# A change to a kernel

A Trainium2 kernel in raw Bass. Each change is traced through the code before it is run; then its result is given, and at the end why.

## The inputs

From the reference program:

~~~python
D_MODEL = 1024
BATCH = 1
SEQ = 512
DEPTH = 1
DEC_BATCH = 8
DEC_SEQ = 1
PAST_LEN = 2048
PAGE_SIZE = 128
D_MIX = 2 * D_MODEL
D_ATTN = D_MIX // 2
D_SSM = D_MIX - D_ATTN
MLA_HEADS = 8
QK_NOPE = 128
QK_ROPE = 64
V_HEAD = D_ATTN // MLA_HEADS
Q_RANK = 384
KV_RANK = 256
ROPE_THETA = 10000.0
SOFTMAX_SCALE = (QK_NOPE + QK_ROPE) ** -0.5
SSD_HEADDIM = 64
SSD_HEADS = D_SSM // SSD_HEADDIM
SSD_GROUPS = 2
HEADS_PER_GROUP = SSD_HEADS // SSD_GROUPS
D_STATE = 128
CONV_W = 4
CONV_DIM = D_SSM + 2 * SSD_GROUPS * D_STATE
CHUNK = 128
Q_BLOCK = 128
EPS = 1e-6
NEG_BIG = -1e30
SPLIT_POINTS = (Q_RANK,
                Q_RANK + KV_RANK,
                Q_RANK + KV_RANK + QK_ROPE,
                Q_RANK + KV_RANK + QK_ROPE + D_ATTN,
                Q_RANK + KV_RANK + QK_ROPE + D_ATTN + D_SSM,
                Q_RANK + KV_RANK + QK_ROPE + D_ATTN + D_SSM + CONV_DIM)
D_IN_PROJ = SPLIT_POINTS[-1] + SSD_HEADS
kernel_name = 'hymba_mla_ssd_decode_step'
~~~

The reference program's inputs, by name, type and shape:

~~~text
x_prompt: float32 [1, 512, 1024]
x_sample: float32 [8, 1, 1024]
cache_ckv: float32 [1, 160, 128, 256]
cache_krope: float32 [1, 160, 128, 64]
state_conv: float32 [1, 8, 3, 1536]
state_ssm: float32 [1, 8, 16, 64, 128]
page_table: int32 [8, 16]
norm_pre: float32 [1, 1024]
w_in: float32 [1, 1024, 4304]
q_a_norm: float32 [1, 384]
w_q_b: float32 [1, 384, 1536]
kv_a_norm: float32 [1, 256]
w_uk: float32 [1, 256, 8, 128]
w_uv: float32 [1, 256, 8, 128]
conv_w: float32 [1, 4, 1536]
conv_b: float32 [1, 1536]
dt_bias: float32 [1, 16]
a_log: float32 [1, 16]
d_skip: float32 [1, 16]
ssm_norm: float32 [1, 1024]
w_out: float32 [1, 2048, 1024]
norm_post: float32 [1, 1024]
~~~

## The kernel

This version passes the check below. Parts that the changes do not touch are left out, as marked.

~~~python
import concourse.bass as bass
from concourse import mybir
from contextlib import ExitStack
F = mybir.dt.float32
R = mybir.dt.float32r
I32 = mybir.dt.int32
ALU = mybir.AluOpType
ACT = mybir.ActivationFunctionType
AX = mybir.AxisListType
P = 128
D = 1024
NT, NB = 512, 8
TT = NT + NB
HALF = TT // 2
KD = D // P
H, NOPE, ROPE, VH = 8, 128, 64, 128
QR, KVR = 384, 256
SH, HD, GR, NS = 16, 64, 2, 128
CH, NCH = 128, 4
XT = 12
# ... lines 21 to 24 left out
EPS = 1e-6
NEG = -1e30
# ... lines 27 to 33 stand in the diff
    UNIT0.append(_u)
# ... lines 35 to 40 stand in the diff
C_PRE, C_QA, C_KV, C_CW, C_CB, C_D, C_SN, C_PN = 0, 8, 11, 13, 61, 73, 81, 89
NCOL = 97
M_ID, M_ONE, M_TRI, M_MQ, M_ML = range(5)
T_E0, T_E1, T_RQ, T_RK = range(4)
NORM_TILES = [8, 3, 2, 4, 4, 16]
NORM_WIDTH = [D, QR, KVR, 512, 512, D]
# ... lines 47 to 68 stand in the diff
for _i, _it in enumerate(ITEMS[:NIN]):
    if _it[0] == "in" and TILES[_it[1]][0] in "zx":
        (ZT if TILES[_it[1]][0] == "z" else XI)[TILES[_it[1]][1]] = _i
TB = TT * 4
A_, B_, C_, D_, K_ = 0, 16 * TB, 32 * TB, 44 * TB, 56 * TB
F_ = K_ + 4 * TB
G_ = F_ + 24576
H_ = G_ + 36864
def build(nc, a):
    ctx = ExitStack()
    BASE = (nc.sbuf_base + 63) // 64 * 64
    def at(name, shape, dt, off):
        return nc.alloc_sbuf_tensor_at(name, shape, dt, offset=BASE + off).ap()
    def sem(name):
        return ctx.enter_context(nc.semaphore(name))
    xw_hi = at("xw_hi", [P, KD, TT], R, A_)
    xw_lo = at("xw_lo", [P, KD, TT], R, A_ + 8 * TB)
# ... lines 86 to 92 stand in the diff
    sinT = at("sinT", [P, TT], F, B_ + 5 * TB)
    r_q = at("r_q", [P, TT], F, B_ + 6 * TB)
# ... lines 95 to 97 left out
    sel = at("sel", [NB, GR, P], F, B_ + 10 * TB)
# ... lines 99 to 104 left out
    xbc = at("xbc", [P, XT, TT], F, C_)
# ... lines 106 to 109 left out
    mixlo_s = at("mixlo_s", [P, 8, TT], R, C_)
# ... lines 111 to 114 left out
    mixlo_a = at("mixlo_a", [P, 8, TT], R, D_)
    outp = at("outp", [P, 8, TT], F, D_ + 8 * TB)
    ckv = at("ckv", [P, 2, TT], F, K_)
    krz = [at("krz0", [P, TT], F, K_ + 2 * TB), at("krz1", [P, TT], F, K_ + 3 * TB)]
    w_raw = [at(f"w_raw{s}", [P, 1024], F, F_ + 4096 * s) for s in range(2)]
# ... lines 120 to 139 left out
    r_pre = at("r_pre", [P, TT], F, H_)
    xres_u = at("xres_u", [P, TT], F, H_ + TB)
    u = [at("u0", [P, TT], F, H_ + TB), at("u1", [P, TT], F, H_ + 2 * TB)]
    sq = [at("sq0", [P, TT], F, H_ + 3 * TB), at("sq1", [P, TT], F, H_ + 4 * TB)]
    xdte = [at("xdte0", [P, 512], F, H_ + 3 * TB), at("xdte1", [P, 512], F, H_ + 4 * TB)]
    sqs = at("sqs", [P, TT], F, H_ + 5 * TB)
# ... lines 146 to 150 left out
    for name, shape in (("cm", [P, 5, P]), ("cols", [P, NCOL]), ("rows", [P, 2, SH]), ("qlp", [P, 2, NB, 32]),
# ... lines 152 to 170 left out
        if name == "qru":
            ys = at("ys", [P, 8, NB], F, o)
            gs = at("gs", [P, 8, NB], F, o + 256)
            gq = at("gq", [P, 8, NB], F, o + 512)
            zs = at("zs", [P, 8, NB], F, o + 512)
            gsum = at("gsum", [P, GR, NB], F, o + 768)
# ... lines 177 to 180 left out
    cm, cols, rows, qlp, qrl, qru = (small[k] for k in ("cm", "cols", "rows", "qlp", "qrl", "qru"))
    ckbc, olT, xlast, dtt, acum, toend, ealast = (small[k] for k in ("ckbc", "olT", "xlast", "dtt", "acum", "toend", "ealast"))
    nmh, alpha, rs, lsum, epsc, nmx, rsum = (small[k] for k in ("nmh", "alpha", "rs", "lsum", "epsc", "nmx", "rsum"))
    ident_r = at("ident_r", [P, P], R, CM_ + 4 * P * M_MQ)
    mask_r = at("mask_r", [P, P], R, CM_ + 4 * P * M_ML)
    def col(c):
        return cols[:, c:c + 1]
    pm = ctx.enter_context(nc.psum_tensor("pm", [P, 4, 512], F))
    px = ctx.enter_context(nc.psum_tensor("px", [P, 4, 512], F))
# ... lines 190 to 194 left out
    s_wl = [sem(f"w_loaded{s}") for s in range(4)]
# ... lines 196 to 201 left out
    s_ea, s_bcs = [sem(f"ea_loaded{s}") for s in range(2)], [sem(f"bcs_loaded{s}") for s in range(2)]
    s_ssm, s_xr, s_cv = sem("final_state_stored"), sem("x_reloaded"), sem("conv_tail_stored")
# ... lines 204 to 210 stand in the diff
    a_xhi, a_whi, a_sq, a_rt = sem("xw_hi_done"), sem("w_hi_done"), sem("squares_done"), sem("roots_done")
    a_qhi, a_dt, a_silu, a_tap = sem("qn_hi_done"), sem("dt_exp_done"), sem("silu_done"), sem("conv_tap_done")
# ... lines 213 to 215 left out
    a_v, a_p, a_ring = sem("v_copied"), sem("probs_done"), sem("ring_read")
    v_xlo, v_wlo, v_r, v_ev = sem("xw_lo_done"), sem("w_lo_done"), sem("norm_factor_done"), sem("projection_out")
# ... lines 218 to 221 left out
                                       sem("o_lat_read"))
# ... lines 223 to 232 stand in the diff
    v_scaled, g_scaled, g_fin = sem("out_scaled"), sem("last_out_scaled"), sem("last_out_done")
    p_tot, g_xe, v_gs, v_sn = sem("group_total"), sem("x_to_end_done"), sem("sample_gated"), sem("sample_normed")
    g_sqg, v_gm = sem("group_squares_added"), sem("ssm_normed")
# ... lines 236 to 240 left out
    halves = [slice(0, HALF), slice(HALF, TT)]
    def slot(i):
        return i % 2 if i < NIN else (i - NIN + 2) % 4
    def loaded(i):
# ... lines 245 to 252 stand in the diff
        return 1 + RING_AT[use] % 2
    def steps(i, r=None):
        return [n for n, (item, k) in enumerate(SLOT) if item == i and r in (None, k // 8)]
    def sums(i, r):
        return [n for n, (item, k) in enumerate(VSLOT) if item == i and k // 8 == r]
# ... lines 258 to 263 left out
    def _(sp):
        def load_item(i):
            it, s = ITEMS[i], slot(i)
            if i >= NIN + 4:
                sp.wait_ge(v_wlo, i - 3)
            elif i >= NIN + 2:
                sp.wait_ge(p_o, 4 * H)
            elif i >= NIN:
                sp.wait_ge(p_y, 8)
            elif i >= 2:
                sp.wait_ge(v_wlo, i - 1)
            if it[0] == "in":
                sp.dma_start(w_raw[s], a["w_in"][it[1]]).then_inc(s_wl[s], 16)
# ... lines 277 to 283 stand in the diff
                sp.wait_ge(p_pn, n - 3)
# ... lines 285 to 289 left out
        for k in range(4):
            sp.dma_start(xraw[:, 2 * k:2 * k + 2, :], a["xT"][:, 2 * k:2 * k + 2, :]).then_inc(s_x[k], 16)
            if k < 2:
                load_item(k)
        sp.dma_start(cm, a["cm"]).then_inc(s_const, 16)
# ... lines 295 to 331 left out
        def load_uk(h):
            if h >= 2:
                sp.wait_ge(p_ring, RING_AT["k", h - 2] + 1)
            sp.dma_start(w_uk[:, h % 2], a["w_uk"][:, h]).then_inc(s_ukl[h % 2], 16)
        def load_state(b):
            sp.dma_start(hring[b], a["ssm_state"][b]).then_inc(s_hl[b], 16)
        def load_bcs(b):
            if b >= 2:
                sp.wait_ge(v_dot, 8 * (b - 1))
                sp.wait_ge(v_h, 8 * (b - 1))
            sp.dma_start(bcs[b % 2], bc_dram.rearrange("(k b) n -> b k n", b=NB)[b].partition_broadcast(P))\
              .then_inc(s_bcs[b % 2], 16)
        def store_state(b):
            sp.wait_ge(v_h, 8 * b + 8)
            sp.dma_start(a["o_ssms"][b], hring[b]).then_inc(s_hs0 if b < 2 else s_hst, 16)
# ... lines 347 to 376 left out
        sp.dma_start(a["o_ssm"], st[:, NCH - 1, :]).then_inc(s_ssm, 16)
        load_uk(2)
        load_uk(3)
        load_state(0)
        sp.wait_ge(p_st, 2 * NCH)
        load_state(1)
        sp.wait_ge(s_bcd, 16)
# ... lines 384 to 425 stand in the diff
            if m < SHARE:
# ... lines 427 to 429 left out
            sp.dma_start(a["o_y"][:, m, halves[h]], outp[:, m, halves[h]]).then_inc(s_out, 16)
        for i in range(NIN + 26, len(ITEMS)):
# ... lines 432 to 434 left out
        for n, (m0, m1) in enumerate(LAST):
            sp.wait_ge(v_fin, SHARE + n + 1)
            sp.dma_start(a["o_y"][:, m0:m1, halves[1]], outp[:, m0:m1, halves[1]]).then_inc(s_out, 16)
        sp.wait_ge(s_ssm, 16)
# ... lines 439 to 442 left out
    def _(act):
        def hi(i):
# ... lines 445 to 451 stand in the diff
                act.wait_ge(p_o, 4 * H)
            elif i >= NIN:
                act.wait_ge(p_y, 8)
            elif i >= 2:
                act.wait_ge(p_acc, UNIT0[i - 1])
            act.activation(w_hi[s][:, 0:n], w_raw[s][:, 0:n], ACT.Copy).then_inc(a_whi, 1)
        def square(inst, j, src):
            n, width = SQ0[inst] + j, NT if inst in (3, 4) else TT
            if inst == 0:
                act.activation((sqa, sqb)[j // 4][:, j % 4, :], src, ACT.Square).then_inc(a_sq, 1)
# ... lines 462 to 471 left out
            act.activation(sq[n % 2][:, 0:width], src, ACT.Square).then_inc(a_sq, 1)
        def out_square(j):
            h, m = j // 8, j % 8
            if j == 0:
                act.wait_ge(g_sqg, 6)
            if m >= 2:
# ... lines 478 to 484 stand in the diff
        def root(inst, dst):
            for h in range(2):
# ... lines 487 to 496 stand in the diff
                act.wait_ge(a_silu, t - 1)
            act.activation(u[t % 2][:, 0:NT], xbc[:, t, 0:NT], ACT.Copy, scale=col(C_CW + 4 * t + 3)).then_inc(a_tap, 1)
        def silu_x(t):
            act.wait_ge(v_conv, t + 1)
            act.wait_ge(g_last, t + 1)
            act.activation(xbc[:, t, 0:NT], u[t % 2][:, 0:NT], ACT.Silu, bias=col(C_CB + t)).then_inc(a_silu, 1)
        def silu_z(t):
            act.wait_ge(v_ev, UNIT0[ZT[t]] + 2)
            act.activation(z[:, t, :], z[:, t, :], ACT.Silu).then_inc(a_zs, 1)
        def copy_ptb(n):
# ... lines 507 to 509 left out
            act.activation(ptb[:, n % 2, :], px[:, 2, 0:P], ACT.Copy).then_inc(a_ptb, 1)
# ... lines 511 to 600 left out
        def decays(h):
            act.wait_ge(s_acb[h % 6], 16 * (h // 6 + 1))
            for c in range(NCH):
                x = dec[h % 6][:, CH * c:CH * c + CH]
                last = act.activation(x, x, ACT.Relu, bias=acum[:, SH * c + h:SH * c + h + 1], scale=-1.0)
            last.then_inc(a_fall, 1)
            act.wait_ge(a_fall, h + 1)
            act.activation(dec[h % 6], dec[h % 6], ACT.Exp, scale=-1.0).then_inc(a_dec, 1)
        def state_decay(n):
            b = n // 2
            act.wait_ge(s_hl[b], 16)
            for t in range(4 * (n % 2), 4 * (n % 2) + 4):
                act.activation(hring[b][:, t, :], hring[b][:, t, :], ACT.Copy, scale=dxs[:, 1, t, b:b + 1]).then_inc(a_h, 1)
        def gated_square(t):
            act.wait_ge(g_gate, t + 1)
            square(3 + t // 4, t % 4, xbc[:, t, 0:NT])
        def exp_ea(t):
            act.wait_ge(s_ea[t % 2], 32 * (t // 2 + 1))
            act.activation(ea[:, t % 2, :], ea[:, t % 2, :], ACT.Exp).then_inc(a_ea, 1)
# ... lines 620 to 627 left out
        def exps(h, b):
            n_ = 4 * h + b
            act.wait_ge(v_m, n_ + 1)
            if h >= 2:
                act.wait_ge(p_ring, RING_AT["t", h - 2, 3] + 1)
            i0, n, k = poff(b), P * (b + 1), 4 * (h % 2) + b
            act.activation(pr[:, h % 2, i0:i0 + n], px[:, n_ % 3, 0:n], ACT.Exp, bias=nmx[:, k:k + 1], accum_out=rsum[:, k:k + 1])\
               .then_inc(a_p, 1)
        def copy_pt(h, b):
            act.wait_ge(p_ring, RING_AT["t", h, b] + 1)
            if h:
                act.wait_ge(p_o, 4 * h + b - 3)
            act.activation(pt[:, toff(b):toff(b) + 512 - P * b], pm[:, bank(("t", h, b)), 0:512 - P * b], ACT.Copy)\
               .then_inc(a_ring, 1)
        def mix_high(h):
            act.wait_ge(v_mix, h + 1)
            act.activation(mix_hi[:, h, 0:NT], u[h % 2][:, 0:NT], ACT.Copy).then_inc(a_mhi, 1)
        def ssm_high(t):
            act.wait_ge(v_gm, t + 1)
            act.activation(mix_hi[:, 8 + t, 0:NT], xbc[:, t, 0:NT], ACT.Copy).then_inc(a_shi, 1)
# ... lines 648 to 658 left out
        act.activation(u[1][0:32, 0:P], px[0:32, 3, 0:P], ACT.Copy).then_inc(a_bct, 1)
        exp_ea(0)
        exp_ea(1)
        act.wait_ge(s_dx, 64)
        act.activation(dxs[:, 1], dxs[:, 1], ACT.Exp).then_inc(a_dx, 1)
        copy_k(0)
# ... lines 665 to 724 stand in the diff
                out_root(0)
        out_root(1)
    @block.vector
    def _(dve):
        order = [0]
        def link(ins):
            order[0] += 1
            ins.then_inc(v_order, 1)
# ... lines 733 to 738 stand in the diff
        def evac(i):
            it = ITEMS[i]
            for r in range(UNIT0[i + 1] - UNIT0[i]):
                due = [(SLOT[n], sample_max, n) for n in steps(i, r)] + [(VSLOT[n], sample_sum, n) for n in sums(i, r)]
                for _, do, n in sorted(due, key=lambda d: d[0]):
# ... lines 744 to 747 left out
                dve.wait_ge(p_acc, n + 1)
                src = pm[:, n % 4, 0:HALF]
                if it[0] == "in":
                    kind, k = TILES[it[1]]
                    dst = {"qa": lambda: first[:, k, :], "c": lambda: first[:, 3 + k, :], "kd": lambda: first[:, 5, :],
                           "z": lambda: z[:, k, :], "x": lambda: xbc[:, k, :]}[kind]()
                    if i < 3:
                        dve.tensor_copy(dst[:, halves[h]], src).then_inc(v_ev, 1)
                    else:
                        dve.tensor_tensor(dst[:, halves[h]], src, r_pre[:, halves[h]], ALU.mult).then_inc(v_ev, 1)
# ... lines 758 to 769 stand in the diff
            for h in range(2):
                dve.wait_ge(p_aux, X_KR)
                dve.wait_ge(s_rot, 64)
                for src, tab, dst in ((px[:, h, 0:HALF], cosT, sq[0]), (px[:, 2 + h, 0:HALF], sinT, sq[1])):
                    last = dve.tensor_tensor(dst[:, halves[h]], src, tab[:, halves[h]], ALU.mult)
# ... lines 775 to 979 left out
        def head(h):
            dve.wait_ge(a_dec, h + 1)
            dve.tensor_tensor(dec[h % 6], dec[h % 6], cbt[:, h // 8, :], ALU.mult).then_inc(v_dm, 1)
# ... lines 983 to 988 stand in the diff
        def state_update(n):
            b, g = n // 2, n % 2
            if n == 0:
                dve.wait_ge(v_dx, 1)
            dve.wait_ge(s_bcs[b % 2], 16 * (b // 2 + 1))
            dve.wait_ge(a_h, 4 * n + 4)
            for t in range(4 * g, 4 * g + 4):
# ... lines 996 to 1003 stand in the diff
            dve.wait_ge(v_dot, 8 * NB)
            link(dve.tensor_tensor(gs, xbc[:, 0:8, NT:TT], cols[:, C_D:C_D + 8].unsqueeze(2).to_broadcast([P, 8, NB]), ALU.mult))
            link(dve.tensor_tensor(gs, gs, ys, ALU.add))
            link(dve.tensor_tensor(gs, gs, z[:, 8:16, NT:TT], ALU.mult))
            link(dve.tensor_tensor(gq, gs, gs, ALU.mult))
            dve.tensor_reduce(gsum, gq.rearrange("p (g t) b -> p g b t", g=GR), AX.X, ALU.add).then_inc(v_gs, 1)
        def sample_norm():
            dve.wait_ge(a_rt, 7)
            link(dve.reciprocal(r_pre[:, 0:GR * NB], r_pre[:, 0:GR * NB]))
            link(dve.tensor_tensor(gs, gs, cols[:, C_SN:C_SN + 8].unsqueeze(2).to_broadcast([P, 8, NB]), ALU.mult))
            dve.tensor_tensor(gs.rearrange("p (g t) b -> p g t b", g=GR), gs.rearrange("p (g t) b -> p g t b", g=GR),
                              r_pre[:, 0:GR * NB].rearrange("p (g b) -> p g b", g=GR).unsqueeze(2).to_broadcast([P, GR, 4, NB]),
# ... lines 1016 to 1022 stand in the diff
            dve.wait_ge(p_s, n + 1)
            dve.tensor_reduce(nmx[:, 4 * (h % 2) + b:4 * (h % 2) + b + 1], x[:, 0:P * (b + 1)], AX.X, ALU.max,
                              negate=True).then_inc(v_m, 1)
        def inverse_sum(h, b):
            dve.wait_ge(a_p, 4 * h + b + 1)
            k = 4 * (h % 2) + b
            dve.reciprocal(rsum[:, k:k + 1], rsum[:, k:k + 1]).then_inc(v_rs, 1)
        def gated(h):
            b = u[h % 2]
            if h == 1:
                dve.wait_ge(s_bcd, 16)
            dve.wait_ge(p_o, 4 * h + 4)
# ... lines 1035 to 1046 stand in the diff
        def masked_cb(g):
            dve.wait_ge(p_cb, g + 1)
            dve.tensor_tensor(cbt[:, g, :].rearrange("p (c l) -> p c l", c=NCH),
                              px[:, 2 + g, :].rearrange("p (c l) -> p c l", c=NCH),
                              cm[:, M_TRI:M_TRI + 1, :].to_broadcast([P, NCH, CH]), ALU.mult).then_inc(v_cb, 1)
# ... lines 1052 to 1064 left out
        dve.tensor_tensor(z[:, 0:H, NT:TT], z[:, 0:H, NT:TT],
                          px[:, 3, 0:2 * P].rearrange("p (h b k) -> p h b k", h=H, k=4)[:, :, :, 0], ALU.mult).then_inc(v_os, 1)
        dve.wait_ge(v_os, 1)
        dve.tensor_copy(zs, z[:, 0:H, NT:TT]).then_inc(v_zs, 1)
        dve.wait_ge(a_cvs, 2)
# ... lines 1070 to 1133 stand in the diff
            dve.wait_ge(v_scaled, SHARE * h + m + 1)
            dve.tensor_tensor(x, x, (xres_g[:, m] if m < 7 else xres_u)[:, halves[h]], ALU.add).then_inc(v_fin, 1)
        lo(NIN + 2)
# ... lines 1137 to 1152 stand in the diff
                dve.wait_ge(s_xr, 32)
            done = i - NIN - NOUT - 5
# ... lines 1155 to 1157 left out
        inverse(5, r_pre, (1,))
# ... lines 1159 to 1161 left out
    def _(pool):
        pool.memset(epsc, EPS).then_inc(g_init, 1)
        pool.memset(lsum, 1.0).then_inc(g_init, 1)
        pool.memset(qlp, 0.0).then_inc(g_init, 1)
        pool.memset(qrl, 0.0).then_inc(g_init, 1)
        pool.memset(qru, 0.0).then_inc(g_init, 1)
# ... lines 1168 to 1175 stand in the diff
                pool.wait_ge(a_sq, SQ0[inst] + j + 2)
                if j == 0 and inst:
                    pool.wait_ge(p_ss, 2 * inst if inst < 5 else 6)
                if SUM0[inst] + j:
                    pool.wait_ge(g_sq, SUM0[inst] + j)
                first_in = sq[SQ0[inst] % 2] if j == 0 else sqs
                pool.tensor_tensor(sqs, first_in, sq[(SQ0[inst] + j + 1) % 2], ALU.add).then_inc(g_sq, 1)
        for j in range(3):
            pool.wait_ge(a_sq, j + 2)
            if j:
                pool.wait_ge(g_sq, j)
            pool.tensor_tensor(sqs, sqa[:, 0, :] if j == 0 else sqs, sqa[:, j + 1, :], ALU.add).then_inc(g_sq, 1)
        for inst in range(1, 3):
            total(inst)
        for t in range(XT):
            pool.wait_ge(v_ev, UNIT0[XI[t]] + 2)
            pool.tensor_copy(xlast[:, t, :], xbc[:, t, NT - 3:TT]).then_inc(g_last, 1)
# ... lines 1193 to 1201 left out
        def norm(h, b):
            pool.wait_ge(v_rs, 4 * h + b + 1)
            x = pr[:, h % 2, poff(b):poff(b) + P * (b + 1)]
            k = 4 * (h % 2) + b
            pool.tensor_scalar(x, x, rsum[:, k:k + 1], 0.0, ALU.mult, ALU.add).then_inc(g_n, 1)
        def gate(t):
            pool.wait_ge(v_y, t + 1)
            pool.wait_ge(a_zs, 16)
            pool.tensor_tensor(xbc[:, t, 0:NT], xbc[:, t, 0:NT], z[:, 8 + t, 0:NT], ALU.mult).then_inc(g_gate, 1)
        def add_square(t):
            if t % 4 == 0:
                return
            pool.wait_ge(a_sq, SQ0[3] + t + 1)
            n = 3 * (t // 4) + t % 4 - 1
            if n == 3:
                pool.wait_ge(p_ring, RING_AT["sum", 0] + 1)
            if n:
# ... lines 1219 to 1242 stand in the diff
        def out_finish(h, m):
            x, n = outp[:, m, halves[h]], (8 - SHARE) * h + m - SHARE
# ... lines 1245 to 1251 stand in the diff
        for i in range(NIN, NIN + NOUT):
# ... lines 1253 to 1260 left out
    def _(pe):
# ... lines 1262 to 1265 left out
        def project(i):
            it, s = ITEMS[i], i % 2
# ... lines 1268 to 1466 left out
        def y_pair(t):
# ... lines 1468 to 1482 left out
        def ring_bank(use):
            n = RING_AT[use]
            if n >= 2:
                pe.wait_ge(a_ring, n - 1)
            return pm[:, 1 + n % 2, :]
        def group_sum(g):
            out = ring_bank(("sum", g))
            pe.wait_ge(g_sqg, 3 * g + 3)
            pe.matmul(out, cm[:, M_ONE, :], gacc, start=True, stop=True).then_inc(p_ring, 1)
        def keys(h):
            out = ring_bank(("k", h))
            pe.wait_ge(s_ukl[h % 2], 16 * (h // 2 + 1))
# ... lines 1495 to 1505 stand in the diff
                pe.matmul(px[:, n % 3, 0:w], q[:, h, P * b:P * b + P], kn[:, h % 2, 0:w], start=True, stop=False)
                pe.matmul(px[:, n % 3, P * b:w], ident_r, mask_r, start=False, stop=False)
                pe.matmul(px[:, n % 3, 0:w], q[:, 8 + h // 2, P * b:P * b + P], krz[h % 2][:, 0:w], start=False, stop=True)\
                  .then_inc(p_s, 1)
        def probs_t(h, kb):
            out = ring_bank(("t", h, kb))
            for qb in range(kb, 4):
                pe.wait_ge(g_n, 4 * h + qb + 1)
# ... lines 1514 to 1516 left out
        def outs(h, kb):
            pe.wait_ge(a_ring, RING_AT["t", h, kb] + 1)
            if kb == 0:
                if h:
                    pe.wait_ge(v_mix, h)
# ... lines 1522 to 1532 left out
        pe.transpose(px[0:32, 3, 0:P], cvs[:, 1, 8:12, :], cm[:, M_ID, :]).then_inc(p_bct, 1)
# ... lines 1534 to 1547 left out
        for g in range(2):
# ... lines 1549 to 1564 stand in the diff
            probs_t(h, 2)
            outs(h, 1)
# ... lines 1567 to 1595 stand in the diff
        out_norm_total(1)
    return ctx
def laid_out(x_prompt, x_sample, cache_ckv, cache_krope, state_conv, state_ssm, page_table, norm_pre, w_in,
             q_a_norm, w_q_b, kv_a_norm, w_uk, w_uv, conv_w, conv_b, dt_bias, a_log, d_skip, ssm_norm, w_out,
# ... lines 1600 to 1605 left out
    out["xT"] = tiles(np.concatenate([x_prompt[0], x_sample[:, 0]]).T)
    w = w_in[0]
    o = np.cumsum([0, QR, KVR, ROPE, 1024, 1024, 1536, SH])
    qa, c, kr, za, zs, xx, dt = (w[:, o[i]:o[i + 1]] for i in range(7))
# ... lines 1610 to 1683 left out
~~~

## The check

Each version is built for the chip and then run in the instruction-level simulator with its race detector on. The run must end, and the outputs must be finite and agree with the reference within bounds. A version can fail by a data race, a semaphore race, a deadlock, NaN or inf, wrong values, a read of memory that it has not written, or a refusal by the build. The simulator fills memory that was never written with NaN and refuses most reads of bytes that still belong to an earlier tile.

## Change 1, to the kernel above

~~~diff
--- before.py
+++ after.py
@@ -27,7 +27,8 @@
 TILES = ([("qa", k) for k in range(3)] + [("c", k) for k in range(2)] + [("kd", 0)]
          + [("z", k) for k in range(4)] + [("x", k) for k in range(XT)] + [("z", k) for k in range(4, 16)])
 ITEMS = ([("in", j) for j in range(10)] + [("qb", j) for j in range(6)] + [("in", j) for j in range(10, 34)]
-         + [("out", h, m, k, 1 - k if h == 0 else k) for h in range(2) for m in range(8) for k in range(2)])
+         + [("out", h, m, k) for h in range(2) for m0 in (0, 4, 5, 6, 7) for k in range(2)
+            for m in (range(4) if m0 == 0 else (m0,))])
 NIN = 40
 UNIT0, _u = [], 0
 for _it in ITEMS:
@@ -35,6 +36,7 @@
     _u += {"in": 2, "qb": 4, "out": _it[3] if _it[0] == "out" else 0}[_it[0]]
 UNIT0.append(_u)
 NIN_UNITS = UNIT0[NIN]
+HALVES = [sum(it[0] == "out" and it[3] == 0 for it in ITEMS[:i + 1]) for i in range(len(ITEMS))]
 NSTEP = 2 * NPAGE
 SLOT = [divmod(16 * 19 + 3 + 32 * n // 3, 16) for n in range(NSTEP)]
 VSLOT = [divmod(min(16 * 19 + 32 * (n + 1) // 3 + 10, 16 * NIN - 1), 16) for n in range(NSTEP - 1)]
@@ -47,22 +49,20 @@
 SQ0 = [sum(NORM_TILES[:i]) for i in range(7)]
 SUMS = [3, 2, 1, 0, 0, 12]
 SUM0 = [sum(SUMS[:i]) for i in range(7)]
-INV0 = [0, 2, 4, 6, 7, 8]
+INV0 = [0, 2, 4, 6, 6, 6]
 SHARE = 5
 LAST = ((0, 4), (4, 7), (7, 8))
 NOUT = 16
 TOT0 = [0, 2, 4, 6, 6, 7]
 RING = [("k", 0), ("k", 1)]
 for _h in range(H):
-    RING += [("t", _h, 0), ("t", _h, 1)] + ([("k", _h + 2)] if _h + 2 < H else []) + [("t", _h, 2), ("t", _h, 3)]
-    RING += [("sum", _h // 2 - 1)] if _h in (3, 5) else []
+    RING += ([("sum", 0)] if _h == 6 else []) + [("t", _h, 0), ("t", _h, 1)]
+    RING += ([("k", _h + 2)] if _h + 2 < H else []) + [("t", _h, 2), ("t", _h, 3)]
+RING += [("sum", 1)]
 RING_AT = {use: n for n, use in enumerate(RING)}
-SLOT_QUADS = {1: {3: 0}, 2: {3: 1}, 3: {3: 2}, 4: {3: 3}, 5: {3: 4, 4: 5}, 6: {3: 6, 4: 7}, 7: {1: 8, 3: 9}}
-ITEM_QUADS = {NIN + 2 * n: 10 + n for n in range(6)}
-FIRST_NEEDS = {(NIN, 0): 13, (NIN, 6): 14, (NIN, 7): 15, (NIN + 1, 7): 16}
-GROUP_SCALE = {4: (0, 1), 5: (2, 3), 6: (4, 5, 6, 7)}
-SSM_HIGH = {5: (0, 1), 6: (2, 3), 7: (4, 5, 6, 7)}
-SSM_LOW = {5: (0, 1), 6: (2, 3), 7: (4, 5), 8: (6, 7)}
+PAIRS = {0: (0, 1), **{s: (s + 1,) for s in range(1, 7)}}
+HEAD_QUAD = {s: s - 1 for s in range(1, 7)}
+ITEM_QUADS = {NIN + k: 6 + n for n, k in enumerate((3, 4, 6, 7, 9, 10, 11, 12, 14, 15))}
 (X_KR, X_DT, X_AC, X_ACT, X_CK, X_RQ, X_QL, X_SELF) = (1, 2, 3, 4, 5, 6, 10, 11)
 ZT = {}
 XI = {}
@@ -86,7 +86,8 @@
     xdt = at("xdt", [P, NCH, D], F, A_)
     st = at("st", [P, NCH, D], F, A_ + 16384)
     hring = ([at("hring0", [P, 8, NS], F, G_ + 32768), at("hring1", [P, 8, NS], F, G_ + 20480)]
-             + [at(f"hring{b}", [P, 8, NS], F, A_ + 4096 * (b - 2)) for b in range(2, NB)])
+             + [at("hring2", [P, 8, NS], F, A_ + 28672)]
+             + [at(f"hring{b}", [P, 8, NS], F, A_ + 4096 * (b - 3)) for b in range(3, NB)])
     z = at("z", [P, 16, TT], F, B_)
     mix_hi = at("mix_hi", [P, 16, TT], R, B_)
     cosT = at("cosT", [P, TT], F, B_ + 4 * TB)
@@ -204,7 +205,7 @@
     s_acb = [sem(f"acb_loaded{s}") for s in range(6)]
     s_hl, s_hst = [sem(f"state_loaded{s}") for s in range(NB)], sem("state_stored")
     s_hs0 = sem("early_states_stored")
-    a_mask = sem("mask_rounded")
+    a_mask, a_gf, a_out = sem("mask_rounded"), sem("group_factor_done"), sem("out_copied")
     v_cb, a_fall = sem("cb_masked"), sem("decay_exponents_done")
     s_ukl = [sem(f"w_uk_loaded{s}") for s in range(2)]
     s_kv = [sem(f"w_uv_loaded{s}") for s in range(2)]
@@ -223,10 +224,11 @@
     v_cs, v_xdt, v_st, v_dm, v_y = sem("conv_sample_done"), sem("xdt_done"), sem("states_done"), sem("decay_cb_done"), sem("y_done")
     v_dot = sem("sample_dots_done")
     a_shi, v_h, v_dx = sem("ssm_hi_done"), sem("sample_states_done"), sem("sample_dx_done")
-    v_mlo, v_zs, a_zh = sem("mix_lo_done"), sem("sample_gated_copied"), sem("sample_gated_high")
+    v_mla, v_mls, v_zs, a_zh = (sem("attn_lo_done"), sem("ssm_lo_done"), sem("sample_gated_copied"),
+                                sem("sample_gated_high"))
     v_os, v_m, v_rs, v_mix, v_fin = sem("o_sample_gated"), sem("max_done"), sem("row_sum_done"), sem("attn_gated"), sem("y_out_done")
     g_init, g_sq, g_last = sem("pool_init"), sem("squares_used"), sem("xlast_saved")
-    g_acm, g_n, g_gate, g_order = sem("acum_masked"), sem("probs_normed"), sem("ssm_gated"), sem("pool_order")
+    g_n, g_gate = sem("probs_normed"), sem("ssm_gated")
     p_acc, p_half, p_ss, p_aux = sem("acc_full"), sem("out_first_half_used"), sem("square_totals"), sem("aux_full")
     p_sc, p_tr, p_pv, p_pn = sem("page_scored"), sem("prob_transposed"), sem("o_lat_transposed"), sem("page_values_done")
     v_upd = sem("o_lat_updated")
@@ -245,8 +247,6 @@
         if i < NIN:
             return 16 * (i // 2 + 1)
         return 16 * ((i - NIN) // 4 + 1 + (NIN // 2 if slot(i) < 2 else 0))
-    def quads(s, b):
-        return [SLOT_QUADS[s][b]] if b in SLOT_QUADS.get(s, ()) else []
     def item_quads(i):
         return [ITEM_QUADS[i]] if i in ITEM_QUADS else []
     def bank(use):
@@ -277,7 +277,7 @@
             elif it[0] == "qb":
                 sp.dma_start(w_raw[s][:, 0:768], a["w_qb"][it[1]]).then_inc(s_wl[s], 16)
             else:
-                sp.dma_start(w_raw[s], a["w_out"][it[2], it[4]]).then_inc(s_wl[s], 16)
+                sp.dma_start(w_raw[s], a["w_out"][it[2], it[3]]).then_inc(s_wl[s], 16)
         def load_pages(n):
             g, p, s = n // NPAGE, n % NPAGE, n % 4
             if n >= 4:
@@ -384,42 +384,40 @@
         sp.wait_ge(p_cb, 2)
         load_bcs(0)
         load_bcs(1)
+        uk = {1: 4, 2: 5, 3: 6, 4: 7}
         for t in range(5):
             load_acb(2 * t + 6)
             load_acb(2 * t + 7)
             load_ea(t + 2)
-            if t % 2 and t < 4:
-                load_uk(4 + t // 2)
+            if t in uk:
+                load_uk(uk[t])
+            if t == 1:
+                sp.wait_ge(s_ssm, 16)
+                load_state(2)
+        load_bcs(2)
         load_ea(7)
-        load_uk(6)
-        load_uk(7)
+        store_state(0)
+        load_bcs(3)
+        store_state(1)
         sp.wait_ge(p_y, 8)
-        load_state(2)
-        sp.wait_ge(s_ssm, 16)
+        load_item(NIN)
+        sp.wait_ge(s_hs0, 32)
+        load_item(NIN + 1)
         for b in range(3, NB):
             load_state(b)
-        load_bcs(2)
-        store_state(0)
-        store_state(1)
-        sp.wait_ge(s_hs0, 32)
-        sp.wait_ge(v_dot, 16)
-        load_item(NIN)
-        load_item(NIN + 1)
-        load_bcs(3)
+        load_bcs(4)
         sp.wait_ge(s_out, 48)
-        load_bcs(4)
-        load_bcs(5)
         load_item(NIN + 2)
         load_item(NIN + 3)
         sp.dma_start(xres_g, a["xT"][:, 0:7]).then_inc(s_xr, 16)
-        for i in range(NIN + 4, NIN + 18):
+        bc_after = {NIN + 13: 5, NIN + 16: 6, NIN + 19: 7}
+        for i in range(NIN + 4, NIN + 26):
+            if i == NIN + 14:
+                sp.wait_ge(v_mla, 8)
+                sp.dma_start(xres_u, a["xT"][:, 7]).then_inc(s_xr, 16)
             load_item(i)
-            if i in (NIN + 4, NIN + 8):
-                load_bcs(6 + (i - NIN - 4) // 4)
-        sp.wait_ge(v_mlo, 16)
-        sp.dma_start(xres_u, a["xT"][:, 7]).then_inc(s_xr, 16)
-        for i in range(NIN + 18, NIN + 26):
-            load_item(i)
+            if i in bc_after:
+                load_bcs(bc_after[i])
             if i >= NIN + 20:
                 store_state(i - NIN - 18)
         def store_out(h, m):
@@ -445,7 +443,7 @@
             s, n = slot(i), 768 if ITEMS[i][0] == "qb" else 1024
             act.wait_ge(s_wl[s], loaded(i))
             if i >= NIN + 4 and ITEMS[i - 4][3] == 0:
-                act.wait_ge(p_half, (i - 4 - NIN) // 2 + 1)
+                act.wait_ge(p_half, HALVES[i - 4])
             elif i >= NIN + 4:
                 act.wait_ge(p_acc, UNIT0[i - 3])
             elif i >= NIN + 2:
@@ -478,7 +476,8 @@
                 act.wait_ge(g_sq, SUM0[5] + 6 * h + max(m - 2, 1))
             elif h:
                 act.wait_ge(p_ss, 7)
-            act.activation(sq[(SQ0[5] + j) % 2][:, halves[h]], pm[:, UNIT0[NIN + 2 * j] % 4, 0:HALF], ACT.Square).then_inc(a_sq, 1)
+            act.activation(sq[(SQ0[5] + j) % 2][:, halves[h]], pm[:, j % 4, 0:HALF], ACT.Square).then_inc(a_sq, 1)
+            act.activation(outp[:, m, halves[h]], pm[:, j % 4, 0:HALF], ACT.Copy, scale=col(C_PN + m)).then_inc(a_out, 1)
         def out_root(h):
             act.wait_ge(p_ss, 7 + h)
             act.activation(r_pre[:, halves[h]], px[:, h, 0:HALF], ACT.Sqrt, bias=epsc, scale=1.0 / D).then_inc(a_rt, 1)
@@ -487,10 +486,13 @@
                 act.wait_ge(p_ss, (2 * inst if inst < 5 else 6) + h + 1)
                 act.activation(dst[:, halves[h]], px[:, h, 0:HALF], ACT.Sqrt, bias=epsc, scale=1.0 / NORM_WIDTH[inst])\
                    .then_inc(a_rt, 1)
-        def group_root(g, dst):
+        def group_log(g, dst):
             act.wait_ge(p_ring, RING_AT["sum", g] + 1)
-            act.activation(dst[:, 0:NT], pm[:, bank(("sum", g)), :], ACT.Sqrt, bias=epsc, scale=1.0 / NORM_WIDTH[3 + g])\
+            act.activation(dst[:, 0:NT], pm[:, bank(("sum", g)), :], ACT.Ln, bias=epsc, scale=1.0 / NORM_WIDTH[3 + g])\
                .then_inc(a_ring, 1)
+        def group_factor(g, dst):
+            act.wait_ge(a_ring, RING_AT["sum", g] + 1)
+            act.activation(dst[:, 0:NT], dst[:, 0:NT], ACT.Exp, scale=-0.5).then_inc(a_gf, 1)
         def tap(t):
             act.wait_ge(v_ev, UNIT0[XI[t]] + 2)
             if t >= 2:
@@ -665,60 +667,70 @@
         act.wait_ge(p_or, 1)
         act.activation(orow, px[:, 3, KVR:2 * KVR], ACT.Copy).then_inc(a_or, 1)
         copy_k(1)
-        for s in range(-1, H):
-            h = s + 1
-            for b in range(4):
-                if h < H:
-                    exps(h, b)
-                if s >= 0 and b >= 2:
-                    copy_pt(s, b - 2)
-                if b == 1 and 1 <= s <= 4:
-                    gated_square(2 * s - 2)
-            if s < 0:
-                act.wait_ge(v_zs, 1)
-                act.activation(mix_hi[:, 0:H, NT:TT], zs, ACT.Copy).then_inc(a_zh, 1)
-                decays(5)
-                continue
+        for b in range(4):
+            exps(0, b)
+        act.wait_ge(v_zs, 1)
+        act.activation(mix_hi[:, 0:H, NT:TT], zs, ACT.Copy).then_inc(a_zh, 1)
+        decays(5)
+        for s in range(H - 1):
+            exps(s + 1, 0)
+            exps(s + 1, 1)
+            if s == 6:
+                group_log(0, r_pre)
+            copy_pt(s, 0)
+            exps(s + 1, 2)
+            if s == 6:
+                group_factor(0, r_pre)
+            copy_pt(s, 1)
             if s:
                 mix_high(s - 1)
-            if 1 <= s <= 3:
-                exp_ea(2 * s)
-                decays(4 * s + 2)
+                exp_ea(s + 1)
+            if s == 1:
+                gated_square(0)
+            if 1 <= s <= 5:
+                decays(2 * s + 4)
+            exps(s + 1, 3)
+            if s:
+                gated_square(s)
             if s + 2 < H:
                 copy_k(s + 2)
-            if 1 <= s <= 3:
-                decays(4 * s + 3)
             copy_pt(s, 2)
             copy_pt(s, 3)
-            for b in range(5):
-                for n in quads(s + 1, b):
-                    state_decay(n)
-            if 1 <= s <= 4:
-                gated_square(2 * s - 1)
-            if 1 <= s <= 3:
-                exp_ea(2 * s + 1)
-            if 1 <= s <= 2:
-                decays(4 * s + 4)
-                decays(4 * s + 5)
-            for t in SSM_HIGH.get(s, ()):
-                ssm_high(t)
-            if s in (3, 5):
-                group_root(s // 2 - 1, (r_pre, sqs)[s // 2 - 1])
-            if s in (5, 6):
-                hi(NIN + s - 5)
+            if 1 <= s <= 5:
+                decays(2 * s + 5)
+            if s + 1 in HEAD_QUAD:
+                state_decay(HEAD_QUAD[s + 1])
+        copy_pt(H - 1, 0)
+        copy_pt(H - 1, 1)
+        hi(NIN)
+        mix_high(H - 2)
+        copy_pt(H - 1, 2)
+        copy_pt(H - 1, 3)
+        gated_square(H - 1)
+        ssm_high(0)
+        ssm_high(1)
+        hi(NIN + 1)
         mix_high(H - 1)
+        ssm_high(2)
+        ssm_high(3)
         hi(NIN + 2)
         for i in range(NIN, len(ITEMS)):
             if i + 3 < len(ITEMS):
                 hi(i + 3)
+            if i == NIN:
+                group_log(1, sqs)
+                group_factor(1, sqs)
+            if i in (NIN + 1, NIN + 2):
+                for t in range(2):
+                    ssm_high(4 + 2 * (i - NIN - 1) + t)
             for n in item_quads(i):
                 state_decay(n)
             if ITEMS[i][3] == 1:
                 act.wait_ge(p_acc, UNIT0[i + 1])
-                out_square((i - NIN) // 2)
-            if i == NIN + NOUT - 1:
+                out_square(8 * ITEMS[i][1] + ITEMS[i][2])
+            if i == NIN + NOUT + 1:
                 act.wait_ge(p_tot, 1)
-                act.activation(r_pre[:, 0:GR * NB], px[:, 0, 0:GR * NB], ACT.Sqrt, bias=epsc, scale=1.0 / 512).then_inc(a_rt, 1)
+                act.activation(r_pre[:, 0:GR * NB], px[:, 2, 0:GR * NB], ACT.Sqrt, bias=epsc, scale=1.0 / 512).then_inc(a_rt, 1)
                 act.wait_ge(v_sn, 1)
                 act.activation(mix_hi[:, 8:16, NT:TT], gs, ACT.Copy).then_inc(a_mhi, 1)
             if i == NIN + NOUT + 3:
@@ -733,6 +745,8 @@
             dve.wait_ge(v_order, order[0])
         def lo(i):
             s, n = slot(i), 768 if ITEMS[i][0] == "qb" else 1024
+            if i == NIN:
+                dve.wait_ge(s_hs0, 32)
             dve.wait_ge(a_whi, i + 3)
             dve.tensor_tensor(w_lo[s][:, 0:n], w_raw[s][:, 0:n], w_hi[s][:, 0:n].bitcast(F), ALU.subtract)\
                .then_inc(v_wlo, 1)
@@ -758,12 +772,9 @@
                 else:
                     dve.tensor_scalar(q[:, 2 * it[1] + r // 2, halves[h]], src, SCALE, None, ALU.mult).then_inc(v_ev, 1)
         def inverse(inst, r, parts=(0, 1)):
-            for h in (0,) if inst in (3, 4) else parts:
-                x = r[:, 0:NT] if inst in (3, 4) else r[:, halves[h]]
-                if inst in (3, 4):
-                    dve.wait_ge(a_ring, RING_AT["sum", inst - 3] + 1)
-                else:
-                    dve.wait_ge(a_rt, TOT0[inst] + h + 1)
+            for h in parts:
+                x = r[:, halves[h]]
+                dve.wait_ge(a_rt, TOT0[inst] + h + 1)
                 dve.reciprocal(x, x).then_inc(v_r, 1)
                 dve.wait_ge(v_r, INV0[inst] + h + 1)
         def rope_k():
@@ -983,6 +994,8 @@
         def y_pair(t):
             dve.wait_ge(p_y, t + 1)
             dve.wait_ge(a_ea, t + 1)
+            if t >= 3:
+                dve.wait_ge(v_dot, 4 * (t - 2))
             link(dve.scalar_tensor_tensor(xbc[:, t, 0:NT], xbc[:, t, 0:NT], col(C_D + t), px[:, 3, :], ALU.mult, ALU.add))
             link(dve.tensor_tensor(yt[:, CH:NT], pm[:, 0, CH:NT], ea[:, t % 2, :], ALU.mult))
             dve.tensor_tensor(xbc[:, t, CH:NT], xbc[:, t, CH:NT], yt[:, CH:NT], ALU.add).then_inc(v_y, 1)
@@ -996,8 +1009,8 @@
                 dve.scalar_tensor_tensor(hring[b][:, t, :], bcs[b % 2][:, g, :], dxs[:, 0, t, b:b + 1], hring[b][:, t, :], ALU.mult, ALU.add).then_inc(v_h, 1)
         def dots(n):
             b, g = n // 2, n % 2
-            state_update(n)
             dve.wait_ge(v_h, 4 * n + 4)
+            dve.wait_ge(v_y, min(n + 3, 8))
             link(dve.tensor_tensor(prod, hring[b][:, 4 * g:4 * g + 4, :], bcs[b % 2][:, 2 + g:3 + g, :].to_broadcast([P, 4, NS]), ALU.mult))
             dve.tensor_reduce(ys[:, 4 * g:4 * g + 4, b:b + 1], prod, AX.X, ALU.add).then_inc(v_dot, 4)
         def sample_gate():
@@ -1016,7 +1029,7 @@
                               ALU.mult).then_inc(v_sn, 1)
             dve.wait_ge(v_sn, 1)
             dve.wait_ge(a_mhi, H + 1)
-            dve.tensor_tensor(mixlo_s[:, 0:8, NT:TT], gs, mix_hi[:, 8:16, NT:TT].bitcast(F), ALU.subtract).then_inc(v_mlo, 1)
+            dve.tensor_tensor(mixlo_s[:, 0:8, NT:TT], gs, mix_hi[:, 8:16, NT:TT].bitcast(F), ALU.subtract).then_inc(v_mls, 1)
         def mask_max(h, b):
             n = 4 * h + b
             x = px[:, n % 3, :]
@@ -1035,12 +1048,12 @@
             dve.tensor_tensor(b[:, 0:NT], pm[:, 3, :], z[:, h, 0:NT], ALU.mult).then_inc(v_mix, 1)
         def mix_low(h):
             dve.wait_ge(a_mhi, h + 1)
-            dve.tensor_tensor(mixlo_a[:, h, 0:NT], u[h % 2][:, 0:NT], mix_hi[:, h, 0:NT].bitcast(F), ALU.subtract).then_inc(v_mlo, 1)
+            dve.tensor_tensor(mixlo_a[:, h, 0:NT], u[h % 2][:, 0:NT], mix_hi[:, h, 0:NT].bitcast(F), ALU.subtract).then_inc(v_mla, 1)
         def ssm_low(t):
             dve.wait_ge(a_shi, t + 1)
-            dve.tensor_tensor(mixlo_s[:, t, 0:NT], xbc[:, t, 0:NT], mix_hi[:, 8 + t, 0:NT].bitcast(F), ALU.subtract).then_inc(v_mlo, 1)
+            dve.tensor_tensor(mixlo_s[:, t, 0:NT], xbc[:, t, 0:NT], mix_hi[:, 8 + t, 0:NT].bitcast(F), ALU.subtract).then_inc(v_mls, 1)
         def group_scale(t):
-            dve.wait_ge(v_r, INV0[3 + t // 4] + 1)
+            dve.wait_ge(a_gf, t // 4 + 1)
             dve.wait_ge(a_sq, SQ0[3] + t + 1)
             dve.scalar_tensor_tensor(xbc[:, t, 0:NT], xbc[:, t, 0:NT], col(C_SN + t), (r_pre, sqs)[t // 4][:, 0:NT],
                                      ALU.mult, ALU.mult).then_inc(v_gm, 1)
@@ -1070,64 +1083,62 @@
         dve.wait_ge(a_dx, 1)
         dve.tensor_tensor(dxs[:, 0], xbc[:, 0:8, NT:TT], dxs[:, 0], ALU.mult).then_inc(v_dx, 1)
         dve.wait_ge(v_os, 1)
-        for s in range(-1, H):
-            h = s + 1
-            for b in range(4):
-                if h < H:
-                    mask_max(h, b)
-                if b == 0 and 2 <= s <= 3:
-                    head(4 * s)
-                    head(4 * s + 1)
-                if b == 1 and 1 <= s <= 4:
-                    y_pair(2 * s - 1)
-                for n in quads(s, b):
-                    dots(n)
-                if h < H and b:
-                    inverse_sum(h, b - 1)
-            if h < H:
-                inverse_sum(h, 3)
-            if s < 0:
-                continue
-            if s in (4, 6):
-                inverse(s // 2 + 1, (r_pre, sqs)[s // 2 - 2])
+        for b in range(4):
+            mask_max(0, b)
+            if b:
+                inverse_sum(0, b - 1)
+        inverse_sum(0, 3)
+        for s in range(H - 1):
+            n = HEAD_QUAD.get(s)
+            mask_max(s + 1, 0)
+            mask_max(s + 1, 1)
+            if 2 <= s <= 6:
+                head(2 * s + 3)
+            inverse_sum(s + 1, 0)
+            mask_max(s + 1, 2)
+            inverse_sum(s + 1, 1)
+            if n is not None:
+                state_update(n)
+            mask_max(s + 1, 3)
             if s:
                 mix_low(s - 1)
             else:
                 dve.wait_ge(a_zh, 1)
                 dve.tensor_tensor(mixlo_a[:, 0:H, NT:TT], zs, mix_hi[:, 0:H, NT:TT].bitcast(F), ALU.subtract)
                 head(5)
-            if 1 <= s <= 3:
-                head(4 * s + 2)
-                head(4 * s + 3)
-            if s <= 3:
-                y_pair(2 * s)
-            if s == H - 1:
-                for t in SSM_LOW[s]:
-                    ssm_low(t)
+            inverse_sum(s + 1, 2)
+            y_pair(PAIRS[s][0])
+            if 1 <= s <= 5:
+                head(2 * s + 4)
+            inverse_sum(s + 1, 3)
+            if n is not None:
+                dots(n)
+            if s == 6:
+                for t in range(4):
+                    group_scale(t)
             gated(s)
-            for n in quads(s, 4):
-                dots(n)
-            if s < H - 1:
-                for t in SSM_LOW.get(s, ()):
-                    ssm_low(t)
-            for t in GROUP_SCALE.get(s, ()):
-                group_scale(t)
-            if s in (5, 6):
-                lo(NIN + s - 5)
-        for t in SSM_LOW[8]:
-            ssm_low(t)
+            if s == 0:
+                y_pair(1)
+        lo(NIN)
+        mix_low(H - 2)
+        ssm_low(0)
+        ssm_low(1)
+        gated(H - 1)
+        lo(NIN + 1)
         mix_low(H - 1)
+        ssm_low(2)
+        ssm_low(3)
         def finish_last(n):
             m0, m1 = LAST[n]
             x = outp[:, m0:m1, halves[1]]
-            dve.wait_ge(v_ev, NIN_UNITS + 8 + m1)
+            dve.wait_ge(a_out, 8 + m1)
             dve.tensor_tensor(x, x, r_pre[:, halves[1]].unsqueeze(1).to_broadcast([P, m1 - m0, HALF]), ALU.mult).then_inc(v_scaled, 1)
             dve.wait_ge(v_scaled, SHARE + n + 1)
             dve.tensor_tensor(x, x, xres_g[:, m0:m1, halves[1]] if m1 < 8 else xres_u[:, halves[1]].unsqueeze(1), ALU.add)\
                .then_inc(v_fin, 1)
         def finish(h, m):
             x = outp[:, m, halves[h]]
-            dve.wait_ge(v_ev, NIN_UNITS + 8 * h + m + 1)
+            dve.wait_ge(a_out, 8 * h + m + 1)
             dve.tensor_tensor(x, x, r_pre[:, halves[h]], ALU.mult).then_inc(v_scaled, 1)
         def residual(h, m):
             x = outp[:, m, halves[h]]
@@ -1137,16 +1148,18 @@
         for i in range(NIN, len(ITEMS)):
             if i + 3 < len(ITEMS):
                 lo(i + 3)
-            _, h, m, kk, _ = ITEMS[i]
+            if i in (NIN + 2, NIN + 3):
+                ssm_low(2 * (i - NIN))
+                ssm_low(2 * (i - NIN) + 1)
+            if i in (NIN + 1, NIN + 2):
+                group_scale(2 * (i - NIN) + 2)
+                group_scale(2 * (i - NIN) + 3)
             for n in item_quads(i - 1):
+                state_update(n)
                 dots(n)
-            if i == NIN + NOUT - 4:
+            if i == NIN + NOUT + 1:
                 sample_gate()
-            if kk == 1:
-                dve.wait_ge(a_sq, SQ0[5] + 8 * h + m + 1)
-                dve.tensor_scalar(outp[:, m, halves[h]], pm[:, UNIT0[i] % 4, 0:HALF], col(C_PN + m), None, ALU.mult)\
-                    .then_inc(v_ev, 1)
-            if i == NIN + NOUT - 1:
+            if i == NIN + NOUT + 2:
                 sample_norm()
             if i == NIN + NOUT + 4:
                 inverse(5, r_pre, (0,))
@@ -1168,8 +1181,6 @@
         pool.memset(dtw[:, 0, :], 0.0).then_inc(g_init, 1)
         for i in range(2):
             last = pool.memset(krz[i], 0.0)
-            if i == 0:
-                last.then_inc(g_order, 1)
         last.then_inc(g_init, 1)
         def total(inst):
             for j in range(SUMS[inst]):
@@ -1219,24 +1230,29 @@
                 pool.wait_ge(g_sqg, n)
             pool.tensor_tensor(gacc, sq[SQ0[3] % 2][:, 0:NT] if t % 4 == 1 else gacc, sq[(SQ0[3] + t) % 2][:, 0:NT], ALU.add)\
                 .then_inc(g_sqg, 1)
-        for s in range(-1, H):
-            h = s + 1
-            for b in range(4):
-                if h < H:
-                    norm(h, b)
-                if b == 1 and 1 <= s <= 4:
-                    gate(2 * s - 1)
-            if 1 <= s <= 4:
-                add_square(2 * s - 2)
-            if 0 <= s <= 3:
-                gate(2 * s)
-            if 1 <= s <= 4:
-                add_square(2 * s - 1)
+        for b in range(4):
+            norm(0, b)
+        for s in range(H - 1):
+            norm(s + 1, 0)
+            norm(s + 1, 1)
+            if s == 6:
+                add_square(5)
+            if s:
+                gate(s)
+            norm(s + 1, 2)
+            norm(s + 1, 3)
+            if s == 0:
+                gate(0)
+            elif s != 5:
+                add_square(s)
+        gate(H - 1)
+        add_square(H - 1)
         def out_add(h, j):
             hs = halves[h]
             pool.wait_ge(a_sq, SQ0[5] + 8 * h + j + 2)
             if j == 0:
                 pool.wait_ge(p_ss, 6)
+                pool.wait_ge(v_gm, 8)
             pool.wait_ge(g_sq, SUM0[5] + 6 * h + j)
             pool.tensor_tensor(sqs[:, hs], sq[SQ0[5] % 2][:, hs] if j == 0 else sqs[:, hs],
                                sq[(SQ0[5] + j + 1) % 2][:, hs], ALU.add).then_inc(g_sq, 1)
@@ -1245,7 +1261,7 @@
             if m == SHARE:
                 pool.wait_ge(s_xr, 32)
                 pool.wait_ge(v_r, INV0[5] + h + 1)
-                pool.wait_ge(v_ev, NIN_UNITS + 8 * h + 8)
+                pool.wait_ge(a_out, 8 * h + 8)
             pool.tensor_tensor(x, x, r_pre[:, halves[h]], ALU.mult).then_inc(g_scaled, 1)
             pool.wait_ge(g_scaled, n + 1)
             pool.tensor_tensor(x, x, (xres_g[:, m] if m < 7 else xres_u)[:, halves[h]], ALU.add).then_inc(g_fin, 1)
@@ -1495,11 +1511,11 @@
             for r in range(2):
                 last = pe.matmul(out, w_uk[:, h % 2, r, :], ckv[:, r, 0:NT], start=r == 0, stop=r == 1)
             last.then_inc(p_ring, 1)
-        def scores(h):
+        def scores(h, blocks):
             pe.wait_ge(a_ring, RING_AT["k", h] + 1)
             if h == 0:
                 pe.wait_ge(a_mask, 2)
-            for b in range(4):
+            for b in blocks:
                 n, w = 4 * h + b, P * (b + 1)
                 if n >= 3:
                     pe.wait_ge(a_p, n - 2)
@@ -1549,16 +1565,20 @@
             last = pe.transpose(px[:, 3, P * g:P * g + P], orow[:, P * g:P * g + P], cm[:, M_ID, :])
         last.then_inc(p_os, 1)
         pe.wait_ge(v_st, 2 * NCH)
-        scores(0)
+        scores(0, range(4))
         pe.wait_ge(v_os, 1)
         pe.wait_ge(a_v, 8)
         for h in range(H):
             if h + 1 < H:
-                scores(h + 1)
+                scores(h + 1, range(3))
+            if h == 6:
+                group_sum(0)
             probs_t(h, 0)
             probs_t(h, 1)
-            if h < 4:
-                y_pair(2 * h)
+            if h + 1 < H:
+                scores(h + 1, (3,))
+            if h in PAIRS:
+                y_pair(PAIRS[h][0])
             if h + 2 < H:
                 keys(h + 2)
             outs(h, 0)
@@ -1567,29 +1587,36 @@
             probs_t(h, 3)
             outs(h, 2)
             outs(h, 3)
-            if h < 4:
-                y_pair(2 * h + 1)
-            if h in (3, 5):
-                group_sum(h // 2 - 1)
+            if h == 0:
+                y_pair(1)
         for i in range(NIN, len(ITEMS)):
-            s, (_, h, m, kk, k2) = slot(i), ITEMS[i]
-            n = UNIT0[i]
+            s, (_, h, m, k2) = slot(i), ITEMS[i]
+            n = 8 * h + m
             pe.wait_ge(v_wlo, i + 1)
-            if kk == 0 and n >= NIN_UNITS + 4:
-                pe.wait_ge(v_ev, n - 3)
-            if (h, m, kk) == (1, 0, 1):
-                pe.wait_ge(v_mlo, 17)
+            if k2 == 0:
+                if n >= 4:
+                    pe.wait_ge(a_out, n - 3)
+                elif n == 0:
+                    pe.wait_ge(v_y, 8)
+                elif n == 3:
+                    pe.wait_ge(v_mix, H)
+                else:
+                    pe.wait_ge(a_ring, len(RING) - 2 + n)
+            if (h, m, k2) == (1, 0, 1):
+                pe.wait_ge(v_mls, 9)
             xl = (mixlo_a, mixlo_s)[k2]
             for k in range(8):
-                if (i, k) in FIRST_NEEDS:
-                    pe.wait_ge(v_mlo, FIRST_NEEDS[i, k])
+                if n == 0:
+                    pe.wait_ge((v_mla, v_mls)[k2], k + 1)
                 c = slice(P * k, P * k + P)
                 last = three(pm[:, n % 4, 0:HALF], w_lo[s][:, c], w_hi[s][:, c], xl[:, k, halves[h]],
-                             mix_hi[:, 8 * k2 + k, halves[h]], kk == 0 and k == 0, kk == 1 and k == 7)
-            last.then_inc(p_acc if kk == 1 else p_half, 1)
-            if i == NIN + NOUT - 1:
+                             mix_hi[:, 8 * k2 + k, halves[h]], k2 == 0 and k == 0, k2 == 1 and k == 7)
+            last.then_inc(p_acc if k2 == 1 else p_half, 1)
+            if i == NIN:
+                group_sum(1)
+            if i == NIN + NOUT + 1:
                 pe.wait_ge(v_gs, 1)
-                pe.matmul(px[:, 0, 0:GR * NB], cm[:, M_ONE, :], gsum.rearrange("p g b -> p (g b)"), start=True, stop=True)\
+                pe.matmul(px[:, 2, 0:GR * NB], cm[:, M_ONE, :], gsum.rearrange("p g b -> p (g b)"), start=True, stop=True)\
                   .then_inc(p_tot, 1)
             if i == NIN + NOUT + 2:
                 out_norm_total(0)
~~~

### Trace

1. Hunks in order.
- ITEMS: out items become `("out",h,m,k)`. Per h: k=0 for m 0..3, k=1 for m 0..3, then m=4..7 with both k.
- HALVES, INV0, RING, PAIRS, HEAD_QUAD and ITEM_QUADS are rebuilt.
- hring2 moves to A_+28672; hring3..7 to A_+0..20480.
- Semaphores a_gf, a_out, v_mla and v_mls are new; g_order goes.
- SP: load order changes for uk, states, bcs, items, xres_u.
- ACT: group_log/group_factor replace group_root; out_square also copies to outp; head and item loops are reordered.
- DVE: y_pair, dots, group_scale and the finishes change waits; the loops are reordered, and sample_gate/sample_norm move.
- Pool: gate/add_square are reordered; out_add gains v_gm.
- PE: scores is split, group sums move, and output banks are n%4 with new waits; the sample total goes to px bank 2.

2. Ring. RING has 2+32+6+2 = 42 entries; sum 0 is entry 32 (bank 1), sum 1 entry 41 (bank 2). ACT at s=6 runs `group_log(0, r_pre)` before `copy_pt(s, 0)`, and the list puts sum 0 before ("t",6,0). Middle head 3: copies t0, t1, k5, t2, t3, the same as the list. At i=NIN the log of sum 1 follows the four copies of head 7. The orders agree.

3. Output banks. Do n=0..3 overwrite live banks? n=0 waits v_y 8 (bank 0). n=1 waits a_ring 41, so entry 40 in bank 1 is read. n=2 waits a_ring 42, so sum 1 in bank 2 is read. n=3 waits v_mix 8 (bank 3). For n=4, `pe.wait_ge(a_out, n - 3)` asks for 1, meaning output 0 copied; n=11 asks for 8. Four open accumulation groups sit in four different banks, so no start flag clears another's bits. Closed by those waits.

4. y pairs. At s, `PAIRS[s]` is s+1. Pair 3 at s=2 uses heads 6 and 7: head(6) at s=1, head(7) at s=2 after mask_max(3,1). decays(7) ended ACT's s=1. DVE's added wait for t=3 is v_dot 4, from dots(0) at s=1; for t=7, v_dot 20, from dots(4) at s=5. In return dots(5) at s=6 waits v_y 8, given by y_pair(7) earlier in that trip. No cycle.

5. hring2 takes bytes A_+28672..32768, which is st[:,3]. `sp.wait_ge(s_ssm, 16)` precedes load_state(2), so its store has finished. PE's reads of st are left out; the shape of yt (columns from CH) suggests chunks 0..2 only. States 3 to 7 load after p_y 8.

6. Weight slots 2 and 3 are at unseen offsets. load_bcs(3) waits v_dot 16 before load_item(NIN), and s_hs0 32 guards load_item(NIN+1) and lo(NIN). The printed part is coherent; the aliasing of gacc with xres_g cannot be read here.

7. bcs on SP. bcs(5) comes after load_item(NIN+13), whose wait is v_wlo NIN+10, given by lo(NIN+9) at DVE's i=NIN+6. Quads 10 and 11 use it at i=NIN+10 and 11. bcs(7) comes after load NIN+19, which needs lo(NIN+15) at DVE's i=NIN+12, and quad 14 is at i=NIN+15. No cycle on this queue.

8. Pool: add_square(5) waits for sum 0's p_ring at s=6. PE issues group_sum(0) after scores(7,0..2), which need only a_p from head 6 and first exps of head 7. gated_square(6) follows on ACT after exps(7,3). No circle in the printed lines.

9. Second group factor. ACT at i=NIN does hi(NIN+3), log, exp. DVE scales tiles 4,5 at NIN+1 and 6,7 at NIN+2; ACT's ssm_high takes them in the same trips; ssm_low(4..7) run at NIN+2 and NIN+3. PE first needs v_mls at item NIN+4. sqs is protected by Pool's `pool.wait_ge(v_gm, 8)`. Good.

10. The sample chain, with NOUT=16. DVE at i=NIN+17 runs lo(NIN+20), then sample_gate, giving v_gs. PE after item NIN+17 waits v_gs 1 and gives p_tot. ACT at i=NIN+17 runs hi(NIN+20), waits p_tot, issues the Sqrt, then executes `act.wait_ge(v_sn, 1)`. Who gives v_sn? Only sample_norm, now under `if i == NIN + NOUT + 2:`, so DVE's trip i=NIN+18.

11. What does DVE's trip NIN+18 do first? `if i + 3 < len(ITEMS): lo(i + 3)`. len(ITEMS) is 40+32 = 72, and NIN+21 = 61, so lo(61) is issued. It does `dve.wait_ge(a_whi, i + 3)`, a_whi ≥ 64. The increments come from hi, one per item, plus some in unseen lines. Through hi(60) that is 61 plus the extras. Could the extras reach 3? Then lo(i) would pass its wait before hi(i) had written w_hi[s], which it reads; the passing version would race on every item. So the threshold has to mean hi(i) done (two extras), and at this point a_whi is at most 63.

12. Where is hi(61)? Only at the top of ACT's trip i=58 = NIN+18, behind the v_sn wait of trip 57. ACT waits for sample_norm; sample_norm stands behind lo(61) on the in-order VectorE queue; lo(61) waits for hi(61) behind ACT's wait. This is a closed circle. Before the change both stood at NIN+NOUT-1: lo(i+3) used hi(i+3) issued before ACT's wait in the same trip, so nothing circled. Each engine has its own instruction stream meeting the others only at semaphores, and the Trainium skill's architecture page gives no way past an unmet wait.

13. Can anything else raise v_sn? The printed `.then_inc(v_sn, 1)` is the one in sample_norm. PE also stops, at v_wlo 62 for item 61, so it cannot free the others.

14. The remaining output code. `finish` now waits a_out 8h+m+1, which matches ACT's output order. hi's reuse wait uses HALVES[i-4], for example 4 for i=NIN+7, the fourth k=0 item. These counts hold.

15. Weighing: the circle of steps 10 to 12 exists on every schedule. The possible aliasing race over gacc or the weight slots rests on unseen offsets and is much weaker. The forecast is a deadlock between ScalarE and VectorE at output item 18.

Verdict before the run: it deadlocks (chance of passing: 4 in 100).

### Result

The version deadlocked.

~~~text
DeadlockException: Deadlock detected!
simulate(): machine quiescent with 45 timeline(s) still parked — deadlock:
  core 0 I-1383: parked on SemWait { wait: SyncWait { sync_type: semaphore, id: 176, ant_name: Some("w_lo_done"), wait_mode: sem_ge_imm, wait_value: Some(62), wait_reg: None }, receive_overhead_ns: 0 }
  core 0 I-2548: parked on SemWait { wait: SyncWait { sync_type: semaphore, id: 230, ant_name: Some("sample_normed"), wait_mode: sem_ge_imm, wait_value: Some(1), wait_reg: None }, receive_overhead_ns: 8 }
  core 0 I-4125: parked on SemWait { wait: SyncWait { sync_type: semaphore, id: 154, ant_name: Some("w_hi_done"), wait_mode: sem_ge_imm, wait_value: Some(64), wait_reg: None }, receive_overhead_ns: 7 }
  core 0 I-4397: parked on SemWait { wait: SyncWait { sync_type: semaphore, id: 177, ant_name: Some("norm_factor_done"), wait_mode: sem_ge_imm, wait_value: Some(7), wait_reg: None }, receive_overhead_ns: 8 }
  core 0 I-8644: parked on SemWait { wait: SyncWait { sync_type: semaphore, id: 202, ant_name: Some("ssm_lo_done"), wait_mode: sem_ge_imm, wait_value: Some(9), wait_reg: None }, receive_overhead_ns: 29 }
[cut]
~~~

## Trying a fix

Steps 10 to 12 found it: ScalarE is parked on `sample_normed` 1 and VectorE on `w_hi_done` 64, in `lo(61)`. The likely owners of `ssm_lo_done` 9 and `w_lo_done` 62 are PE item 60 and SP's load of item 65. `sample_norm` must precede `lo(61)`.

~~~diff
--- before.py
+++ after.py
@@ -1160,5 +1160,4 @@
             if i == NIN + NOUT + 1:
                 sample_gate()
-            if i == NIN + NOUT + 2:
                 sample_norm()
             if i == NIN + NOUT + 4:
~~~

In trip 57 `sample_norm` waits for `a_rt` 7; PE's total after item 57 needs only `v_gs` and `v_wlo` 58, both already given, and ScalarE has issued `hi(60)`. Then `v_sn` 1, `a_mhi` 9 and `v_mls` 9 follow in turn, which frees trip 58 and item 60. No count changes. Left risk: a fault in the final output trips, or wrong values, that the stop hid; Pool had already passed `s_xr` 32 if its line is `v_r` 7. Chance of passing: 85 in 100.

The patched version passed the check.

The run confirms the repair in the simulator; the patched version was not run on a chip. The patch cures the fault. It gives up the one-trip gap between `sample_gate()` and `sample_norm()`, so `lo(61)` now waits for the total and its Sqrt. ScalarE's v_sn wait and copy could instead move behind `hi(61)`. The forecast's "needs only" is false: item 57 also takes `pe.wait_ge(a_out, n - 3)`, a_out 6, given in trip NIN+11.

## Why change 1 failed

VectorE's next look-ahead needs ScalarE's: `lo(61)` waits for `hi(61)`. A ScalarE wait that stands before `hi(61)` may therefore ask VectorE only for what it issues before `lo(61)`. Before the change both halves stood in one trip, after that trip's `hi` and `lo`, which kept this order. The rule comes from the code's waits and the architecture page: each engine runs its own stream and meets the others only at semaphores. A chip would hang as well, on this order of instructions.

The trace in hindsight. The forecast was right, and steps 10 to 12 decided it. Step 13 is false on where PE stops: item 60 is (1, 0, 1), so PE stops there at `pe.wait_ge(v_mls, 9)` and never reaches item 61; its conclusion that PE cannot free the others holds. Three slips changed nothing: in step 8 scores(7,0..2) need a_ring 30 and a_p 26 to 28, the latter all from head 6, and no exps of head 7; in step 4 `PAIRS[s]` is s+1 only from s=1 on, and `PAIRS[0]` is (0, 1); in step 4 ACT's s=1 ends with state_decay(1), after decays(7). The two extra increments of `a_whi` in step 11 were inferred, since those lines are left out; the parked wait for 64 agrees with them. Step 5 guessed from the shape of yt which chunks PE reads, and steps 5 and 6 left slot offsets and the gacc aliasing open; the deadlocked run does not settle them, and the patched version passed the check with those lines unchanged, in the simulator only.

To carry over. When one half of a handshake between two engines moves to another trip of a software-pipelined loop, list what each engine issues first in that trip, here the look-ahead `hi(i + 3)` and `lo(i + 3)`, and follow whether each wait's increment stands behind the other's wait.
